# A change to a kernel

A Trainium2 kernel in Tile. Each change is traced through the code before it is run; then its result is given, and at the end why.

## The inputs

From the reference program:

~~~python
D_MODEL = 1024
BATCH = 1
SEQ = 1024
DEPTH = 1
CHUNK = 64
Q_BLOCK = 128
POOL_WINDOWS = (2, 4, 8, 16)
N_POOL_GROUPS = len(POOL_WINDOWS)
POOL_GROUP_DIM = D_MODEL // 8
POOL_DIM = N_POOL_GROUPS * POOL_GROUP_DIM
N_HEADS = 8
HEAD_DIM = D_MODEL // 16
V_HEAD_DIM = 2 * HEAD_DIM
QK_DIM = N_HEADS * 2 * HEAD_DIM
V_DIM = N_HEADS * V_HEAD_DIM
IN_DIM = POOL_DIM + 2 * QK_DIM + V_DIM
D_FF = 4 * D_MODEL
N_BRANCHES = 2
EPS = 1e-6
kernel_name = "hybrid_pool_diffattn_gated_encoder"
_drawn_inputs = setup_inputs
def setup_inputs(seed: int = 0) -> dict:
    key = jax.random.key(seed)
    ks = jax.random.split(key, 20)
    f32 = jnp.float32
    def nrm(k, shape, fan_in):
        return jax.random.normal(k, shape, f32) * (fan_in ** -0.5)
    def gain(k, shape):
        return 1.0 + 0.05 * jax.random.normal(k, shape, f32)
    return {
        "x": jax.random.normal(ks[0], (BATCH, SEQ, D_MODEL), f32),
        "g_mix": gain(ks[1], (DEPTH, D_MODEL)),
        "w_in": nrm(ks[2], (DEPTH, D_MODEL, IN_DIM), D_MODEL),
        "w_pool_grp": nrm(ks[3], (DEPTH, N_POOL_GROUPS, POOL_GROUP_DIM, POOL_GROUP_DIM), POOL_GROUP_DIM),
        "pool_scale": gain(ks[4], (DEPTH, POOL_DIM)),
        "g_q": gain(ks[5], (DEPTH, HEAD_DIM)),
        "g_k": gain(ks[6], (DEPTH, HEAD_DIM)),
        "lambda_qk": 0.1 * jax.random.normal(ks[7], (DEPTH, 4, HEAD_DIM), f32),
        "g_sub": gain(ks[8], (DEPTH, V_HEAD_DIM)),
        "w_branch_pool": nrm(ks[9], (DEPTH, POOL_DIM, D_MODEL), POOL_DIM),
        "w_branch_attn": nrm(ks[10], (DEPTH, V_DIM, D_MODEL), V_DIM),
        "w_gate": nrm(ks[11], (DEPTH, D_MODEL, N_BRANCHES * D_MODEL), D_MODEL),
        "b_gate": 0.01 * jax.random.normal(ks[12], (DEPTH, N_BRANCHES * D_MODEL), f32),
        "w_out": nrm(ks[13], (DEPTH, D_MODEL, D_MODEL), D_MODEL),
        "g_ffn": gain(ks[14], (DEPTH, D_MODEL)),
        "w_up": nrm(ks[15], (DEPTH, D_MODEL, D_FF), D_MODEL),
        "w_down": nrm(ks[16], (DEPTH, D_FF, D_MODEL), D_FF),
    }
def setup_inputs(seed=0):
    import zlib
    import numpy as np
    out = dict(_drawn_inputs(seed))
    spreads = {}
    factors = {'pool_scale': 2.671, 'g_q': 2.828, 'g_k': 2.782, 'g_sub': 2.739, 'b_gate': 8.0}
    for name, (base, spread) in spreads.items():
        noise = np.random.default_rng([zlib.crc32(name.encode()), seed]).standard_normal(out[name].shape)
        drawn = base * np.exp(spread * noise) if base else spread * noise
        out[name] = __import__('jax').numpy.asarray(drawn.astype(out[name].dtype))
    for name, factor in factors.items():
        out[name] = (out[name] * factor).astype(out[name].dtype)
    return out
~~~

## The kernel

This version passes the check below.

~~~python
from contextlib import ExitStack
import concourse.bass as bass
import concourse.tile as tile
from concourse import mybir
from concourse.masks import make_identity
from concourse._compat import with_exitstack
F32 = mybir.dt.float32
F32R = mybir.dt.float32r
I32 = mybir.dt.int32
AF = mybir.ActivationFunctionType
ALU = mybir.AluOpType
AX = mybir.AxisListType
PSUM = bass.MemoryType.PSUM
DRAM = bass.MemoryType.DRAM
P = 128
S = 1024
D = 1024
NT = S // P
NK = D // P
H = 8
HD = 64
POOLD = 512
WINDOWS = (2, 4, 8, 16)
EPS = 1e-6
MASKED = 1.0e30
BIG = 3.0e38
UPS = (
    ((0, 0), (1, 0), (0, 1), (1, 1), (2, 0), (2, 1), (3, 0), (3, 1)),
    tuple((i, th) for i in range(4) for th in range(2)),
)
LAST = ((0, 0, 512), (1, 0, 256), (1, 256, 256))
LAMBDA_INIT = 0.2
N_U = 11
N_W = 8
N_RAW = 2
N_V = 6
N_QKVW = 8 * H
N_SC = 8
LAG = 1
FU = 170
START = "x0 g n0 w0 w1 w2u w3u x1 s0p s1 x2 s2p s3 x3"
NX = [int(c) - 2 for c in "01222345"]
LX = [int(c) - 2 for c in "00002233"]
G_DIST = 1
G_COLS = 2
N_YU = 5
N_Q = 3
N_QN = 2
P2ONLY = 0
N_Z = 2
N_S = 2
N_T = 2
N_F = 1
N_FW = 4
N_FR = 2
G_FIRST = 6
G_Z = 13
N_FO = 2
O = "B1 C2 H6 D3 R7 E4 F5 W-2 A0"
ORDER = [(w[0], int(w[1:])) for w in O.split()]
@with_exitstack
def encoder_kernel(
    ctx: ExitStack,
    tc: tile.TileContext,
    x: bass.AP,
    g_mix: bass.AP,
    w_in: bass.AP,
    w_pool_grp: bass.AP,
    pool_scale: bass.AP,
    g_q: bass.AP,
    g_k: bass.AP,
    lambda_qk: bass.AP,
    g_sub: bass.AP,
    w_branch_pool: bass.AP,
    w_branch_attn: bass.AP,
    w_gate: bass.AP,
    b_gate: bass.AP,
    w_out: bass.AP,
    g_ffn: bass.AP,
    w_up: bass.AP,
    w_down: bass.AP,
    out: bass.AP,
):
    nc = tc.nc
    x, out = x[0], out[0]
    w_in, w_gate, w_out = w_in[0], w_gate[0], w_out[0]
    w_branch_pool, w_branch_attn = w_branch_pool[0], w_branch_attn[0]
    w_up, w_down, w_pool_grp = w_up[0], w_down[0], w_pool_grp[0]
    const = ctx.enter_context(tc.tile_pool(name="const", bufs=1))
    hpool = ctx.enter_context(tc.tile_pool(name="hpool", bufs=16))
    wpool = ctx.enter_context(tc.tile_pool(name="wpool", bufs=N_W))
    up = ctx.enter_context(tc.tile_pool(name="up", bufs=N_U))
    rpool = ctx.enter_context(tc.tile_pool(name="rpool", bufs=N_RAW))
    fp = ctx.enter_context(tc.tile_pool(name="fp", bufs=1))
    ps_z = ctx.enter_context(tc.tile_pool(name="ps_z", bufs=N_Z, space=PSUM))
    ps_f = ctx.enter_context(tc.tile_pool(name="ps_f", bufs=N_F, space=PSUM))
    dram = ctx.enter_context(tc.tile_pool(name="dram", bufs=1, space=DRAM))
    def htile(shape, dt, name):
        return hpool.tile(shape, dt, tag="H", name=name)
    def ut(shape, dt, name):
        return up.tile(shape, dt, tag="U", name=name)
    def raw(shape, name):
        return rpool.tile(shape, F32, tag="raw", name=name)
    def f(ap):
        return ap.bitcast(F32)
    def split(hi, lo, src, lo_eng=None):
        nc.scalar.copy(hi, src)
        (lo_eng or nc.vector).tensor_tensor(lo, src, f(hi), op=ALU.subtract)
    def mm3(ps, lhs_hi, lhs_lo, rhs_hi, rhs_lo, first, last):
        nc.tensor.matmul(ps, lhs_hi, rhs_hi, start=first, stop=False)
        nc.tensor.matmul(ps, lhs_hi, rhs_lo, start=False, stop=False)
        nc.tensor.matmul(ps, lhs_lo, rhs_hi, start=False, stop=last)
    wcount = [0]
    def wt(shape, name):
        wcount[0] += 1
        if wcount[0] > N_QKVW and wcount[0] % (N_W + N_FW) < N_FW:
            return fp.tile(shape, F32R, tag="fw", name=name, bufs=N_FW)
        return wpool.tile(shape, F32R, tag="W", name=name)
    def fo_tile(name):
        return fp.tile([P, 528], F32, tag="fo", name=name, bufs=N_FO)
    def fr_tile(shape, name):
        return fp.tile(shape, F32, tag="fr", name=name, bufs=N_FR)
    def fu_tile(name):
        return fp.tile([P, S], F32, tag="fu", name=name)
    def load_cols(src, c0, name, nk=NK):
        rw = raw([P, nk, P], f"r{name}")
        nc.sync.dma_start(rw, src[0 : nk * P, c0 : c0 + P].rearrange("(kk p) c -> p kk c", p=P))
        ws = []
        for j in range(0, nk, 4):
            w = wt([P, 2, 4, P], f"w{name}_{j}")
            split(w[:, 0], w[:, 1], rw[:, j : j + 4, :], nc.gpsimd)
            ws.append(w)
        return ws
    def load_cols2(src, c0, name):
        rw = raw([P, 4, 2 * P], f"r{name}")
        nc.sync.dma_start(rw, src[0 : 4 * P, c0 : c0 + 2 * P].rearrange("(kk p) c -> p kk c", p=P))
        ws = []
        for j in range(2):
            w = wt([P, 2, 4, P], f"w{name}_{j}")
            split(w[:, 0], w[:, 1], rw[:, :, j * P : (j + 1) * P], nc.gpsimd)
            ws.append([w])
        return ws
    def load_rows(src, r0, c0, name):
        rw = raw([P, 2, 512], f"r{name}")
        nc.sync.dma_start(rw, src[r0 : r0 + 2 * P, c0 : c0 + 512].rearrange("(kk p) c -> p kk c", p=P))
        ws = []
        for j in range(2):
            w = wt([P, 2, 512], f"w{name}_{j}")
            split(w[:, 0], w[:, 1], rw[:, j, :], nc.gpsimd)
            ws.append(w)
        return ws
    def proj_T(ps, ws, rhs, th, nk=NK):
        for k in range(nk):
            w = ws[k // 4]
            r_hi, r_lo = rhs(k, th)
            mm3(ps, w[:, 0, k % 4, :], w[:, 1, k % 4, :], r_hi, r_lo, k == 0, k == nk - 1)
        return ps
    def load_split(src, r0, name, tile_fn, scale=None):
        rw = raw([P, S], f"r{name}")
        nc.sync.dma_start(rw, src[r0 : r0 + P, :])
        if scale is not None:
            rb, row = scale
            nc.sync.dma_start(rb, row.partition_broadcast(P))
            nc.vector.scalar_tensor_tensor(rw, rw, gs, rb, op0=ALU.mult, op1=ALU.mult)
        ts = []
        for th in range(2):
            t = tile_fn([P, 2, 512], F32R, f"{name}_{th}")
            split(t[:, 0, :], t[:, 1, :], rw[:, th * 512 : (th + 1) * 512])
            ts.append(t)
        return ts
    def gate(gts, c):
        for gt, c0, c1 in gts:
            nc.sync.dma_start(gt, g_dram[c * P : (c + 1) * P, c0:c1])
            nc.scalar.activation(gt, gt, AF.Sigmoid, bias=zero)
    def whole(g):
        return [(g, 0, S)], [g[:, 0:512], g[:, 512:S]]
    def pair(t):
        return t[:, 0, :], t[:, 1, :]
    def branch_pool(d, ws, gts, gp, ps_fn):
        gate(gts, d)
        m = htile([P, S], F32, f"mp{d}")
        for th in range(2):
            ps = proj_T(ps_fn(f"bp{d}_{th}"), ws, lambda k, th: pair(ypT[k][th]), th, nk=4)
            nc.vector.tensor_tensor(m[:, th * 512 : (th + 1) * 512], ps, gp[th], op=ALU.mult)
        mp.append(m)
    identf = const.tile([P, P], F32, name="identf")
    make_identity(nc, identf)
    mhalf = const.tile([P, NT], F32, name="mhalf")
    nc.gpsimd.memset(mhalf, -0.5)
    ones = const.tile([P, P], F32R, name="ones")
    nc.gpsimd.memset(f(ones), 1.0)
    inv = const.tile([P, 16], F32, name="inv")
    for i in range(16):
        nc.gpsimd.memset(inv[:, i : i + 1], 1.0 / (i + 1))
    cols = const.tile([P, 32], F32, name="cols")
    gs = const.tile([P, 1], F32, name="gs")
    zero = const.tile([P, 1], F32, name="zero")
    y_dram = dram.tile([D, S], F32, name="y_dram")
    r_dram = dram.tile([H, S], F32, name="r_dram")
    p_dram = dram.tile([POOLD, S], F32, name="p_dram")
    g_dram = dram.tile([2 * D, S], F32, name="g_dram")
    def rsq(dst, ss, n, c):
        nc.vector.tensor_scalar(dst, ss, c, EPS, op0=ALU.mult, op1=ALU.add)
        nc.gpsimd.tensor_tensor(dst, dst, mhalf[:, :n], op=ALU.pow)
    def norm_transpose(xt, gb, t, dst, hn, small, banks, halves=False):
        th, c0 = t // 4, (t % 4) * P
        ss = small.tile([P, 1], F32, tag="ss", name=f"ss{t}", bufs=2)
        rs = small.tile([P, 1], F32, tag="rs", name=f"rs{t}", bufs=2)
        if halves:
            s1 = small.tile([P, 1], F32, tag="ss1", name=f"ss1{t}")
            nc.scalar.activation(hn[:, 0:512], xt[:, 0:512], AF.Square, accum_out=ss)
            nc.vector.tensor_tensor_reduce(
                out=hn[:, 512:D], in0=xt[:, 512:D], in1=xt[:, 512:D],
                scale=1.0, scalar=D * EPS, op0=ALU.mult, op1=ALU.add, accum_out=s1,
            )
            nc.vector.tensor_scalar(rs, s1, ss, 1.0 / D, op0=ALU.add, op1=ALU.mult)
            nc.gpsimd.tensor_tensor(rs, rs, mhalf[:, 0:1], op=ALU.pow)
        else:
            nc.scalar.activation(hn, xt, AF.Square, accum_out=ss)
            rsq(rs, ss, 1, 1.0 / D)
        for j in range(2):
            js = slice(j * 512, (j + 1) * 512)
            nc.vector.scalar_tensor_tensor(hn[:, js], xt[:, js], rs, gb[:, js], op0=ALU.mult, op1=ALU.mult)
            trp, trtag = banks[j % len(banks)]
            ps = trp.tile([P, 512], F32, tag=trtag, name=f"hps{t}_{j}")
            for i in range(4):
                k = 4 * j + i
                nc.tensor.transpose(ps[:, i * P : (i + 1) * P], hn[:, k * P : (k + 1) * P], identf)
            for i in range(2):
                kp = 2 * j + i
                src = ps[:, i * 256 : (i + 1) * 256].rearrange("p (a b) -> p a b", a=2)
                split(dst[kp, th, 0][:, :, c0 : c0 + P], dst[kp, th, 1][:, :, c0 : c0 + P], src)
    def alloc_T(tile_fn, prefix, th):
        return {
            (kp, th, hl): tile_fn([P, 2, 512], F32R, f"{prefix}{kp}_{th}_{hl}")
            for kp in range(NK // 2)
            for hl in range(2)
        }
    with ExitStack() as ph:
        sp = ph.enter_context(tc.tile_pool(name="sp", bufs=1))
        ps_s = ph.enter_context(tc.tile_pool(name="ps_s", bufs=N_S, space=PSUM))
        ps_o = ph.enter_context(tc.tile_pool(name="ps_o", bufs=1, space=PSUM))
        ps_t = ph.enter_context(tc.tile_pool(name="ps_t", bufs=N_T, space=PSUM))
        def s1(shape, dt, name, tag, bufs=1):
            return sp.tile(shape, dt, tag=tag, name=name, bufs=bufs)
        xs = {}
        def utf(shape, name):
            return ut(shape, F32, name)
        def kv_tiles(h):
            K = [ut([P, 2, 512], F32R, f"K{h}_{i}") for i in range(2)]
            V = [ut([P, 4, 2, P], F32R, f"V{h}_{i}") for i in range(2)]
            KV[h] = (K, V)
        def load_x(t):
            xs[t] = ut([P, D], F32, f"x{t}")
            for c in range(0, D, 512 if t == 0 else D):
                e = c + 512 if t == 0 else D
                nc.sync.dma_start(xs[t][:, c:e], x[t * P : (t + 1) * P, c:e])
        w_qkv = w_in[:, POOLD:].rearrange("(kk p) (s c) -> p kk s c", p=P, s=3)
        Wh = {}
        raws = {}
        def load_w(h, kp, raw_fn=raw):
            rw = raw_fn([P, 2, 384], f"rqkv{h}_{kp}")
            for i in range(2):
                nc.sync.dma_start(
                    rw[:, i, :].rearrange("p (s c) -> p s c", s=3),
                    w_qkv[:, 2 * kp + i, :, h * P : (h + 1) * P],
                )
            raws[h, kp] = rw
        def norm_x(t):
            if t % 4 == 0:
                hT.update(alloc_T(htile, "hT", t // 4))
            if FU >> t & 1:
                hn = fu_tile(f"hn{t}")
            else:
                hn = ut([P, D], F32, f"hn{t}")
            banks = [(ps_t, "tr"), (ps_s, "sc")][: 2 if t < N_SC else 1]
            norm_transpose(xs.pop(t), gmb, t, hT, hn, sp, banks, t == 0)
        def split_w(h, kp, eng):
            rw = raws.pop((h, kp))
            for i in range(2):
                w = wt([P, 2, 384], f"wqkv{h}_{2 * kp + i}")
                split(w[:, 0, :], w[:, 1, :], rw[:, i, :], eng)
                Wh.setdefault(h, []).append(w)
        KV = {}
        hT = {}
        gmb = None
        for w in START.split():
            if w[0] == "x":
                load_x(int(w[1]))
            elif w[0] == "n":
                norm_x(int(w[1]))
            elif w[0] == "w":
                load_w(0, int(w[1]), utf if w[2:] else raw)
            elif w[0] == "s":
                split_w(0, int(w[1]), nc.gpsimd if w[2:] else nc.vector)
            elif w[0] == "g":
                gmb = ut([P, D], F32, "gmb")
                nc.sync.dma_start(gmb, g_mix[0].partition_broadcast(P))
        rows = sp.tile([32, P], F32, name="rows")
        nc.gpsimd.memset(rows, 0.0)
        nc.sync.dma_start(rows[0:16, :], b_gate[0].rearrange("(r p) -> r p", p=P))
        nc.sync.dma_start(rows[16:20, :], pool_scale[0].rearrange("(r p) -> r p", p=P))
        nc.sync.dma_start(rows[20:21, :], g_sub)
        gqk = sp.tile([P, 2, HD], F32, name="gqk")
        nc.sync.dma_start(gqk[:, 0, :], g_q[0].partition_broadcast(P))
        nc.sync.dma_start(gqk[:, 1, :], g_k[0].partition_broadcast(P))
        lqk = s1([P, 4, HD], F32, "lqk", "oq")
        nc.sync.dma_start(lqk, lambda_qk[0].partition_broadcast(P))
        dist = sp.tile([P, S], F32, name="dist")
        def distances():
            di = ut([P, S], I32, "di")
            nc.gpsimd.iota(di, pattern=[[-1, S]], base=S - P, channel_multiplier=1)
            nc.scalar.activation(dist, di, AF.Abs)
            nc.gpsimd.memset(dist[0:64, S - 64 : S], MASKED)
        def columns():
            cols_ps = ps_t.tile([P, 512], F32, tag="tr", name="cols_ps")
            nc.tensor.transpose(cols_ps[:, 0:32], rows, identf[0:32, 0:32])
            nc.vector.tensor_copy(cols, cols_ps[:, 0:32])
            nc.vector.tensor_scalar(gs, cols[:, 20:21], 1.0 - LAMBDA_INIT, None, op0=ALU.mult)
        def small_params():
            nc.vector.scalar_tensor_tensor(
                gg, gqk[:, 0, :], HD ** -0.5, gqk[:, 1, :], op0=ALU.mult, op1=ALU.mult
            )
            nc.vector.tensor_tensor(lp, lqk[:, 0:4:2, :], lqk[:, 1:4:2, :], op=ALU.mult)
            nc.vector.tensor_reduce(ls, lp, axis=AX.X, op=ALU.add)
            nc.scalar.activation(ls, ls, AF.Exp)
            nc.vector.scalar_tensor_tensor(
                nlam, ls[:, 1:2], -LAMBDA_INIT, ls[:, 0:1], op0=ALU.add, op1=ALU.subtract
            )
        gg = sp.tile([P, HD], F32, name="gg")
        lp = sp.tile([P, 2, HD], F32, name="lp")
        ls = sp.tile([P, 2], F32, name="ls")
        nlam = sp.tile([P, 1], F32, name="nlam")
        st = {}
        ATs = {}
        Zs = {}
        SS = {}
        gghs = {}
        def head_start(h):
            gghs[h] = sp.tile([P, HD], F32, tag="ggh", name=f"ggh{h}", bufs=2)
            nc.gpsimd.tensor_scalar(gghs[h], gg, -(2.0 ** (h + 1)), None, op0=ALU.mult)
            kv_tiles(h)
            Zs[h] = sp.tile([P, 2, NT], F32, tag="Z", name=f"Z{h}", bufs=2)
            SS[h] = sp.tile([P, NT], F32, tag="SS", name=f"SS{h}", bufs=2)
        def stage_qkv(h, t):
            th, c0 = t // 4, (t % 4) * P
            z = ps_z.tile([P, 512], F32, tag="z", name=f"z{h}_{t}")
            st[h, t] = {"z": z}
            for k in range(NK):
                l_hi = hT[k // 2, th, 0][:, k % 2, c0 : c0 + P]
                l_lo = hT[k // 2, th, 1][:, k % 2, c0 : c0 + P]
                w = Wh[h][k]
                mm3(z[:, 0:384], l_hi, l_lo, w[:, 0, :], w[:, 1, :], k == 0, k == NK - 1)
                yield
        def stage_prep(h, t):
            th = t // 4
            V, ggh = KV[h][1], gghs[h]
            z = st[h, t]["z"]
            sq = s1([P, 256], F32, f"sq{h}_{t}", "sq")
            ms = sp.tile([P, 4], F32, tag="ms", name=f"ms{h}_{t}", bufs=3)
            nc.scalar.activation(sq, z[:, 0:256], AF.Square)
            nc.vector.tensor_reduce(ms, sq.rearrange("p (a b) -> p a b", a=4), axis=AX.X, op=ALU.add)
            rsq(ms, ms, 4, 1.0 / HD)
            split(V[th][:, t % 4, 0, :], V[th][:, t % 4, 1, :], z[:, 256:384])
            qn = s1([P, 4, HD], F32, f"qn{h}_{t}", "qn", N_QN)
            nc.vector.tensor_tensor(
                qn,
                z[:, 0:256].rearrange("p (a b) -> p a b", a=4),
                ms.unsqueeze(2).broadcast_to([P, 4, HD]),
                op=ALU.mult,
            )
            nc.gpsimd.tensor_tensor(
                qn[:, 2:4, :], qn[:, 2:4, :], ggh.unsqueeze(1).broadcast_to([P, 2, HD]), op=ALU.mult
            )
            st[h, t] = {"qn": qn}
            yield
        def stage_qkT(h, t):
            th, c0 = t // 4, (t % 4) * P
            K, qn = KV[h][0][th], st[h, t]["qn"]
            tr = ps_t.tile([P, 512], F32, tag="tr", name=f"tk{h}_{t}")
            for i in range(2):
                nc.tensor.transpose(
                    tr[:, i * P : (i + 1) * P], qn[:, 2 * i : 2 * i + 2, :].rearrange("p a b -> p (a b)"), identf
                )
            Q = sp.tile([P, 2, 2, P], F32R, tag="Q", name=f"Q{h}_{t}", bufs=N_Q)
            halves = (slice(0, HD), slice(HD, P))
            for m in range(2):
                own, other = halves[m], halves[1 - m]
                q, k = tr[own, 0:P], tr[own, P : 2 * P]
                k_hi, q_hi = K[own, m, c0 : c0 + P], Q[own, m, 0, :]
                nc.scalar.copy(k_hi, k)
                nc.vector.tensor_tensor(K[other, m, c0 : c0 + P], k, f(k_hi), op=ALU.subtract)
                nc.scalar.copy(q_hi, q)
                nc.vector.tensor_tensor(Q[other, m, 0, :], q, f(q_hi), op=ALU.subtract)
                nc.vector.tensor_tensor(Q[own, m, 1, :], q, f(q_hi), op=ALU.subtract)
                nc.scalar.copy(Q[other, m, 1, :], q)
            st[h, t]["Q"] = Q
            yield
        def stage_scores(h, t):
            K, Q = KV[h][0], st[h, t]["Q"]
            n = (t + 1) * P
            if t < 4:
                sb = ut([P, 2, 512], F32, f"s{h}_{t}")
                s = [sb[:, 0, :], sb[:, 1, :]]
            else:
                s = [ut([P, S], F32, f"s{h}_{t}_{i}") for i in range(2)]
            nm = sp.tile([P, 2, 2], F32, tag="nm", name=f"nm{h}_{t}", bufs=3)
            Z = Zs[h]
            o0 = S - P - P * t
            for i in range(2):
                last = None
                for c in range(0, n, 512):
                    w = min(512, n - c)
                    sc = ps_s.tile([P, 512], F32, tag="sc", name=f"sc{h}_{t}_{i}_{c}")
                    rhs = K[c // 512][:, i, 0:w]
                    dst = sc[:, 0:w]
                    if w == P:
                        rhs = rhs.unsqueeze(1).broadcast_to([P, 2, P])
                        dst = sc[:, 0 : 2 * P].rearrange("p (a b) -> p a b", a=2)
                    nc.tensor.matmul(dst, Q[:, i, 0, :], rhs, start=True, stop=False)
                    nc.tensor.matmul(dst, Q[:, i, 1, :], rhs, start=False, stop=True)
                    acc = nm[:, i, c // 512 : c // 512 + 1]
                    nc.vector.tensor_tensor_reduce(
                        out=s[i][:, c : c + w], in0=sc[:, 0:w], in1=dist[:, o0 + c : o0 + c + w],
                        scale=2.0 ** -(h + 1), scalar=BIG if last is None else last,
                        op0=ALU.add, op1=ALU.min, accum_out=acc,
                    )
                    last = acc
                    if c + 512 < n:
                        yield
                nc.scalar.activation(
                    s[i][:, 0:n], s[i][:, 0:n], AF.Exp, bias=last, scale=-1.0, accum_out=Z[:, i, t : t + 1]
                )
                if i == 0:
                    yield
            cf = sp.tile([P, 1], F32, tag="cf", name=f"cf{h}_{t}", bufs=3)
            nc.vector.reciprocal(cf, Z[:, 1, t : t + 1])
            nc.vector.scalar_tensor_tensor(cf, cf, Z[:, 0, t : t + 1], nlam, op0=ALU.mult, op1=ALU.mult)
            nc.vector.scalar_tensor_tensor(
                s[0][:, 0:n], s[1][:, 0:n], cf, s[0][:, 0:n], op0=ALU.mult, op1=ALU.add
            )
            if (h, t) == (H - 1, NT - 1):
                nc.vector.tensor_scalar(zero, Z[:, 1, t : t + 1], 0.0, None, op0=ALU.mult)
            st[h, t]["a"] = s[0]
            yield
        def new_AT(h, p):
            views, groups = {}, []
            for j in range(0, 2 * p + 2, 4):
                if 2 * p + 2 - j >= 4:
                    hi = ut([P, 4, 256], F32R, f"AT{h}_{p}_{j}h")
                    lo = ut([P, 4, 256], F32R, f"AT{h}_{p}_{j}l")
                else:
                    b = ut([P, 2, 2, 256], F32R, f"AT{h}_{p}_{j}")
                    hi, lo = b[:, 0], b[:, 1]
                groups.append((hi, lo))
                for i in range(min(4, 2 * p + 2 - j)):
                    views[j + i] = (hi[:, i, :], lo[:, i, :])
            for v in views[2 * p + 1]:
                nc.gpsimd.memset(f(v[:, 0:P]), 0.0)
            ATs[h, p] = (views, groups)
        def stage_aT(h, t):
            p, qc = t // 2, (t % 2) * P
            if t % 2 == 0:
                new_AT(h, p)
            groups = ATs[h, p][1]
            a = st[h, t]["a"]
            for j in range((t + 4) // 4):
                nb = min(4, t + 1 - 4 * j)
                ta = ps_t.tile([P, 512], F32, tag="tr", name=f"ta{h}_{t}_{j}")
                for i in range(nb):
                    nc.tensor.transpose(
                        ta[:, i * P : (i + 1) * P], a[:, (4 * j + i) * P : (4 * j + i + 1) * P], identf
                    )
                src = ta[:, 0 : nb * P].rearrange("p (a b) -> p a b", a=nb)
                hi, lo = groups[j]
                split(hi[:, 0:nb, qc : qc + P], lo[:, 0:nb, qc : qc + P], src)
                if j == (t + 4) // 4 - 1:
                    del st[h, t]
                yield
        def stage_pv(h, p):
            V, views = KV[h][1], ATs.pop((h, p))[0]
            po = ps_o.tile([P, 512], F32, tag="o", name=f"po{h}_{p}")
            nkt = 2 * p + 2
            for kt in range(nkt):
                v = V[kt // 4]
                mm3(
                    po[:, 0:256], v[:, kt % 4, 0, :], v[:, kt % 4, 1, :],
                    views[kt][0], views[kt][1], kt == 0, kt == nkt - 1,
                )
                if kt % 2 and kt < nkt - 1:
                    yield
            oS = s1([P, 256], F32, f"oS{h}_{p}", "oS", 2)
            oq = s1([P, 256], F32, f"oq{h}_{p}", "oq")
            nc.scalar.activation(oq, po[:, 0:256], AF.Square)
            nc.scalar.copy(oS, po[:, 0:256])
            nc.scalar.dma_start(y_dram[h * P : (h + 1) * P, p * 256 : (p + 1) * 256], oS)
            oqs = s1([P, 2, 256], F32R, f"oqs{h}_{p}", "oqs")
            split(oqs[:, 0, :], oqs[:, 1, :], oq)
            st[h, p, "o"] = (po, oq, oqs)
            yield
        def stage_ssq(h, p):
            po, oq, oqs = st.pop((h, p, "o"))
            nc.tensor.matmul(po[:, 256:512], ones, oqs[:, 0, :], start=True, stop=False)
            nc.tensor.matmul(po[:, 256:512], ones, oqs[:, 1, :], start=False, stop=True)
            for i in range(2):
                nc.vector.tensor_tensor_reduce(
                    out=oq[:, i * P : (i + 1) * P], in0=po[:, 256 + i * P : 256 + (i + 1) * P], in1=identf,
                    scale=1.0, scalar=0.0, op0=ALU.mult, op1=ALU.add,
                    accum_out=SS[h][:, 2 * p + i : 2 * p + i + 1],
                )
            yield
        def stage_norm(h):
            rz = sp.tile([P, NT], F32, tag="rz", name=f"rz{h}")
            r = sp.tile([P, NT], F32, tag="r", name=f"r{h}")
            nc.vector.reciprocal(rz, Zs[h][:, 0, :])
            nc.vector.tensor_tensor(r, SS[h], rz, op=ALU.mult)
            nc.vector.tensor_tensor(r, r, rz, op=ALU.mult)
            nc.vector.tensor_scalar(r, r, 1.0 / P, EPS, op0=ALU.mult, op1=ALU.add)
            nc.gpsimd.tensor_tensor(r, r, mhalf, op=ALU.pow)
            nc.gpsimd.tensor_tensor(r, r, rz, op=ALU.mult)
            tr = ps_t.tile([P, 512], F32, tag="tr", name=f"trr{h}")
            nc.tensor.transpose(tr[0:NT, 0:P], r, identf)
            rT = sp.tile([NT, P], F32, tag="rT", name=f"rT{h}")
            nc.scalar.copy(rT, tr[0:NT, 0:P])
            nc.scalar.dma_start(r_dram[h].rearrange("(t q) -> t q", q=P), rT)
            yield
        small_params()
        N = H * NT
        def stage(w, g):
            h, t = divmod(g, NT)
            if w == "A":
                if t == 0:
                    head_start(h)
                yield from stage_qkv(h, t)
            elif w == "B":
                yield from stage_prep(h, t)
            elif w == "C":
                yield from stage_qkT(h, t)
            elif w == "D":
                yield from stage_scores(h, t)
            elif w == "E":
                yield from stage_aT(h, t)
            elif w == "F" and t % 2:
                yield from stage_pv(h, t // 2)
            elif w == "H" and t % 2:
                yield from stage_ssq(h, t // 2)
            elif w == "R" and t == NT - 1:
                yield from stage_norm(h)
            elif w == "W" and t == 0 and h:
                for kp in range(NK // 2):
                    load_w(h, kp)
                    split_w(h, kp, nc.gpsimd)
        for g in range(-2, N + 8):
            for t in range(4, NT):
                if LX[t] == g:
                    load_x(t)
            for t in range(1, NT):
                if NX[t] == g:
                    norm_x(t)
            if g == G_DIST:
                distances()
            if g == G_COLS:
                columns()
            gens = {}
            for tok in ORDER:
                if tok not in gens:
                    i = g - tok[1]
                    gens[tok] = stage(tok[0], i) if 0 <= i < N else iter(())
                next(gens[tok], None)
            for gen in gens.values():
                for _ in gen:
                    pass
    def fill_w(src, c0, name):
        ws = []
        for j in range(2):
            rw = fr_tile([P, 4, P], f"fr{name}_{j}")
            nc.sync.dma_start(
                rw, src[j * 512 : (j + 1) * 512, c0 : c0 + P].rearrange("(kk p) c -> p kk c", p=P)
            )
            w = fp.tile([P, 2, 4, P], F32R, tag="fw", name=f"fw{name}_{j}", bufs=N_FW)
            split(w[:, 0], w[:, 1], rw, nc.gpsimd)
            ws.append(w)
        return ws
    nb = [0]
    def spare_bank(name):
        nb[0] += 1
        pool, tag = (ps_f, "f") if nb[0] % 3 == 0 else (ps_z, "z")
        return pool.tile([P, 512], F32, tag=tag, name=name)
    def fill_bank(name):
        return ps_f.tile([P, 512], F32, tag="f", name=name)
    def fill_proj(ws, th, name, bank_fn=fill_bank):
        ps = bank_fn(name)
        for k in range(NK):
            w = ws[k // 4]
            mm3(
                ps, w[:, 0, k % 4, :], w[:, 1, k % 4, :],
                hT[k // 2, th, 0][:, k % 2, :], hT[k // 2, th, 1][:, k % 2, :], k == 0, k == NK - 1,
            )
        return ps
    def pool_group(g):
        win = WINDOWS[g]
        ws = fill_w(w_in, g * P, f"pool{g}")
        rg = fr_tile([P, P], f"rgrp{g}")
        nc.sync.dma_start(rg, w_pool_grp[g])
        wg = fp.tile([P, 2, P], F32R, tag="wg", name=f"wgrp{g}")
        split(wg[:, 0, :], wg[:, 1, :], rg, nc.gpsimd)
        u = fu_tile(f"u{g}")
        for th in range(2):
            ps = fill_proj(ws, th, f"u{g}_{th}")
            nc.scalar.copy(u[:, th * 512 : (th + 1) * 512], ps)
            n0 = 16 * th
            src = u[:, 512 * th - n0 : 512 * (th + 1)]
            n = 512 + n0
            cur, sh = src, 1
            while sh < win:
                nxt = fo_tile(f"sum{g}_{th}_{sh}")
                nc.gpsimd.tensor_copy(nxt[:, 0:sh], cur[:, 0:sh])
                nc.vector.tensor_tensor(nxt[:, sh:n], cur[:, sh:n], cur[:, 0 : n - sh], op=ALU.add)
                cur = nxt
                sh *= 2
            e = 0
            if th == 0:
                e = win - 1
                nc.vector.tensor_tensor(cur[:, 0:e], cur[:, 0:e], inv[:, 0:e], op=ALU.mult)
                nc.vector.tensor_tensor(cur[:, 0:e], cur[:, 0:e], src[:, 0:e], op=ALU.subtract)
            e += n0
            nc.vector.scalar_tensor_tensor(
                cur[:, e:n], cur[:, e:n], 1.0 / win, src[:, e:n], op0=ALU.mult, op1=ALU.subtract
            )
            m = fp.tile([P, 2, 512], F32R, tag="mx", name=f"mix{g}_{th}")
            split(m[:, 0, :], m[:, 1, :], cur[:, n0:n])
            yield
            ps = ps_f.tile([P, 512], F32, tag="f", name=f"yp{g}_{th}")
            mm3(ps, wg[:, 0, :], wg[:, 1, :], m[:, 0, :], m[:, 1, :], True, True)
            yp = fo_tile(f"yps{g}_{th}")
            nc.scalar.activation(yp[:, 0:512], ps, AF.Copy, scale=cols[:, 16 + g : 17 + g])
            nc.scalar.dma_start(p_dram[g * P : (g + 1) * P, th * 512 : (th + 1) * 512], yp[:, 0:512])
    def gate_cols(c):
        ws = fill_w(w_gate, c * P, f"gate{c}")
        for th in range(2):
            ps = fill_proj(ws, th, f"g{c}_{th}", spare_bank if c >= G_Z else fill_bank)
            fo = fo_tile(f"go{c}_{th}")
            nc.scalar.activation(fo[:, 0:512], ps, AF.Identity, bias=cols[:, c : c + 1])
            nc.scalar.dma_start(g_dram[c * P : (c + 1) * P, th * 512 : (th + 1) * 512], fo[:, 0:512])
            yield
    def gates():
        for c in range(2 * NK - 2):
            yield from gate_cols(c)
        for gen in [gate_cols(c) for c in (2 * NK - 2, 2 * NK - 1)] * 2:
            next(gen)
            yield
    gate_units = gates()
    for _ in range(G_FIRST):
        next(gate_units)
    for g in range(4):
        for _ in pool_group(g):
            next(gate_units)
    for _ in gate_units:
        pass
    if P2ONLY:
        return
    vpool = ctx.enter_context(tc.tile_pool(name="vpool", bufs=N_V))
    pb = ctx.enter_context(tc.tile_pool(name="pb", bufs=5, space=PSUM))
    nbank = [0]
    def vt(shape, dt, name):
        return vpool.tile(shape, dt, tag="V", name=name)
    def bank(name):
        nbank[0] += 1
        i = nbank[0] % 8
        if i < 5:
            return pb.tile([P, 512], F32, tag="b", name=name)
        return (ps_f if i == 6 else ps_z).tile([P, 512], F32, tag="f" if i == 6 else "z", name=name)
    def tmp(name):
        nbank[1] += 1
        return fr_tile([P, 512], name) if nbank[1] % 2 else fo_tile(name)[:, 0:512]
    nbank.append(0)
    ypT = [load_split(p_dram, g * P, f"ypT{g}", htile) for g in range(4)]
    mp, yT, ws_bp = [], [], []
    for d in range(NK):
        if d % 2 == 0:
            ws_bp = load_cols2(w_branch_pool, d * P, f"bp{d}")
        gp = [tmp(f"gp{d}_{th}") for th in range(2)]
        branch_pool(d, ws_bp[d % 2], [(gp[0], 0, 512), (gp[1], 512, S)], gp, bank)
        rb = fu_tile(f"rb{d}") if d % 2 else ut([P, S], F32, f"rb{d}")
        yT.append(load_split(y_dram, d * P, f"yT{d}", ut if d < N_YU else vt, (rb, r_dram[d])))
    mT = {}
    for d in range(NK):
        ws = load_cols(w_branch_attn, d * P, f"ba{d}")
        ga = fu_tile(f"ga{d}") if d % 2 else ut([P, S], F32, f"ga{d}")
        gate(whole(ga)[0], NK + d)
        for th in range(2):
            hs = slice(th * 512, (th + 1) * 512)
            ps = proj_T(bank(f"ba{d}_{th}"), ws, lambda k, th: pair(yT[k][th]), th)
            mg = tmp(f"mg{d}_{th}")
            nc.vector.tensor_tensor(mg, ps, ga[:, hs], op=ALU.mult)
            nc.gpsimd.tensor_tensor(mg, mg, mp[d][:, hs], op=ALU.add)
            t = htile([P, 2, 512], F32R, f"mT{d}_{th}")
            split(t[:, 0, :], t[:, 1, :], mg)
            mT[d, th] = t
    y = [None] * NT
    def out_proj(ws, t, dh):
        th, c0 = t // 4, (t % 4) * P
        if y[t] is None:
            y[t] = fu_tile("y0") if t == 0 else (vt if t > 1 else ut)([P, D], F32, f"y{t}")
            nc.sync.dma_start(y[t], x[t * P : (t + 1) * P, :])
        ps = bank(f"op{t}_{dh}")
        for d in range(NK):
            mm3(
                ps, mT[d, th][:, 0, c0 : c0 + P], mT[d, th][:, 1, c0 : c0 + P],
                ws[d][:, 0, :], ws[d][:, 1, :], d == 0, d == NK - 1,
            )
        ys = y[t][:, dh * 512 : (dh + 1) * 512]
        nc.vector.tensor_tensor(ys, ps, ys, op=ALU.add)
    h2T = {}
    gfb = ut([P, D], F32, "gfb")
    nc.scalar.dma_start(gfb, g_ffn[0].partition_broadcast(P))
    def w_out_half(dh, tag):
        ws = []
        for d in range(0, NK, 2):
            ws += load_rows(w_out, d * P, dh * 512, f"o{tag}_{d}")
        return ws
    late = []
    def late_norm():
        if late:
            t = late.pop(0)
            if t % 4 == 0:
                h2T.update(alloc_T(htile if t else ut, "h2T", t // 4))
            norm_transpose(y[t], gfb, t, h2T, ut([P, D], F32, f"hm{t}"), fp, [(pb, "b")])
    for th, dh in ((0, 0), (0, 1), (1, 1), (1, 0)):
        if (th, dh) != (1, 1):
            ws = w_out_half(dh, f"{th}{dh}")
        for t in range(4 * th, 4 * th + 4):
            out_proj(ws, t, dh)
            if dh != th:
                late.append(t)
            if len(late) > LAG or dh == th:
                late_norm()
    while len(late) > 1:
        late_norm()
    def h2_rhs(k, th):
        return h2T[k // 2, th, 0][:, k % 2, :], h2T[k // 2, th, 1][:, k % 2, :]
    NC = w_up.shape[1] // 512
    for c in range(NC):
        uT = {}
        ws_up = {}
        for i, th in UPS[c > 0]:
            ff = 4 * c + i
            if i not in ws_up:
                ws_up[i] = load_cols(w_up, ff * P, f"up{ff}")
            ps = proj_T(bank(f"up{ff}_{th}"), ws_up[i], h2_rhs, th)
            rl = tmp(f"rl{ff}_{th}")
            nc.scalar.activation(rl, ps, AF.Relu)
            nc.gpsimd.tensor_tensor(rl, rl, rl, op=ALU.mult)
            ut_fn = ut if (2 * ff + th) % 5 == 4 else htile
            uT[i, th] = ut_fn([P, 2, 512], F32R, f"uT{ff}_{th}")
            split(uT[i, th][:, 0, :], uT[i, th][:, 1, :], rl)
            if c == 0 and (i, th) == (0, 0):
                late_norm()
        ws = {}
        for i in range(0, 4, 2):
            for dh in range(2):
                a, b = load_rows(w_down, (4 * c + i) * P, dh * 512, f"dn{4 * c + i}_{dh}")
                ws[i, dh], ws[i + 1, dh] = a, b
        for t in range(NT):
            th, c0 = t // 4, (t % 4) * P
            for dh, o, n in ((0, 0, 512), (1, 0, 512)) if (c, t) != (NC - 1, NT - 1) else LAST:
                ps = bank(f"dn{c}_{t}_{dh}_{o}")[:, 0:n]
                for i in range(4):
                    mm3(
                        ps, uT[i, th][:, 0, c0 : c0 + P], uT[i, th][:, 1, c0 : c0 + P],
                        ws[i, dh][:, 0, o : o + n], ws[i, dh][:, 1, o : o + n], i == 0, i == 3,
                    )
                c1 = dh * 512 + o
                ys = y[t][:, c1 : c1 + n]
                nc.vector.tensor_tensor(ys, ps, ys, op=ALU.add)
                if c == NC - 1:
                    nc.sync.dma_start(out[t * P : (t + 1) * P, c1 : c1 + n], ys)
_INS = [
    "x", "g_mix", "w_in", "w_pool_grp", "pool_scale", "g_q", "g_k", "lambda_qk", "g_sub",
    "w_branch_pool", "w_branch_attn", "w_gate", "b_gate", "w_out", "g_ffn", "w_up", "w_down",
]
_OUTS = [((1, 1024, 1024), "float32")]
def kernel(**inputs):
    import numpy as _np
    import concourse.bacc as _bacc
    import concourse.tile as _tile
    from concourse import mybir as _mybir
    from concourse.bass_utils import run_bass_kernel_spmd as _run
    nc = _bacc.Bacc("TRN2", target_bir_lowering=False, num_devices=1)
    arrays, args = {}, []
    for name in _INS:
        a = _np.ascontiguousarray(inputs[name])
        arrays[f"in_{name}_dram"] = a
        args.append(nc.dram_tensor(f"in_{name}_dram", a.shape, _mybir.dt.from_np(a.dtype), kind="ExternalInput").ap())
    for i, (shape, dtype) in enumerate(_OUTS):
        dt = _mybir.dt.from_np(_np.dtype(dtype))
        args.append(nc.dram_tensor(f"out_{i}_dram", shape, dt, kind="ExternalOutput").ap())
    with _tile.TileContext(nc, schedule_with_timeline_sim=True) as tc:
        encoder_kernel(tc, *args)
    r = _run(nc, [arrays], core_ids=[0])
    got = tuple(r.results[0][f"out_{i}_dram"] for i in range(len(_OUTS)))
    return got[0]
~~~

## The check

Each version is built for the chip and then run in the instruction-level simulator with its race detector on. The run must end, and the outputs must be finite and agree with the reference within bounds. A version can fail by a data race, a semaphore race, a deadlock, NaN or inf, wrong values, a read of memory that it has not written, or a refusal by the build. The simulator fills memory that was never written with NaN and refuses most reads of bytes that still belong to an earlier tile. Tile gives a tile its slot at its first write; tiles of one tag take their slots in the order in which the code first writes them, while other ready work may be reordered; a deadlock over slots is found when the kernel is built. The race detector takes semaphore waits and drains, with what follows from them, as order. Queue order serves between TensorE's matmuls and transposes, except in the row-tile case below; on another engine it does not order a compute instruction's write after an earlier compute instruction's read, whatever the distance. It also counts as data races, when nothing orders them, two engines on one PSUM bank and 32-partition quadrant, reads included; two matmuls from different row tiles of one tiling mode into one bank and quadrant; and two Pool instructions in which different Q7 cores both read or both write the same 16 partitions, the cores being counted from each operand's start partition. A wait on an engine's compute instruction covers its earlier compute instructions. Most reads of SBUF or PSUM bytes last written under another tensor's name are refused, padding included.

## Change 1, to the kernel above

~~~diff
--- before.py
+++ after.py
@@ -674,10 +674,11 @@
         nbank[1] += 1
         return fr_tile([P, 512], name) if nbank[1] % 2 else fo_tile(name)[:, 0:512]
     nbank.append(0)
+    ws_bp = load_cols2(w_branch_pool, 0, "bp0")
     ypT = [load_split(p_dram, g * P, f"ypT{g}", htile) for g in range(4)]
-    mp, yT, ws_bp = [], [], []
+    mp, yT = [], []
     for d in range(NK):
-        if d % 2 == 0:
+        if d % 2 == 0 and d:
             ws_bp = load_cols2(w_branch_pool, d * P, f"bp{d}")
         gp = [tmp(f"gp{d}_{th}") for th in range(2)]
         branch_pool(d, ws_bp[d % 2], [(gp[0], 0, 512), (gp[1], 512, S)], gp, bank)
@@ -725,7 +726,11 @@
             t = late.pop(0)
             if t % 4 == 0:
                 h2T.update(alloc_T(htile if t else ut, "h2T", t // 4))
-            norm_transpose(y[t], gfb, t, h2T, ut([P, D], F32, f"hm{t}"), fp, [(pb, "b")])
+            if t % 2:
+                hm = fp.tile([P, D], F32, tag="fw", name=f"hm{t}", bufs=N_FW)
+            else:
+                hm = ut([P, D], F32, f"hm{t}")
+            norm_transpose(y[t], gfb, t, h2T, hm, fp, [(pb, "b")])
     for th, dh in ((0, 0), (0, 1), (1, 1), (1, 0)):
         if (th, dh) != (1, 1):
             ws = w_out_half(dh, f"{th}{dh}")
~~~

### Trace

1. Diff in order.
 - Hunk 1a adds `ws_bp = load_cols2(w_branch_pool, 0, "bp0")` ahead of the `ypT` loads; it touches tag `raw` (2 slots) and `wt` tiles.
 - Hunk 1b drops `ws_bp` from the list initialisation, and the guard becomes `d % 2 == 0 and d`.
 - Hunk 2 gives odd-`t` `hm` a `[P, D]` F32 tile in pool `fp`, tag `fw`, bufs 4; even `t` stays in tag `U`.

2. Hunk 1: does d = 0 or d = 1 lose its weights? For d = 0 the guard is false and `ws_bp[0]` comes from the early load; d = 1 uses `ws_bp[1]`; d = 2, 4, 6 load as before. `load_split` takes its tiles from `htile`, never `wt`, so the `wt` numbering is unchanged. The raw order is now bp0, ypT0..3, each raw tile read by its own splits only, with nothing held across. This part closes.

3. Hunk 2, size and legality. A `fw` tile `[P, 2, 4, P]` at 4 bytes is 4096 bytes per partition, and `[P, D]` F32 is also 4096, so the tag does not grow. `hm` is written by `nc.scalar.activation(hn, xt, AF.Square, accum_out=ss)` and by VectorE, then read by transposes, all in SBUF. The Trainium skill's SBUF page lets all engines read SBUF and all but TensorE write it. No fault here.

4. Who else holds `fw`? `wt` uses it when `wcount[0] > N_QKVW and wcount[0] % (N_W + N_FW) < N_FW`, that is count mod 12 below 4 after 64.
 - QKV: 8 heads × 8 tiles gives counts 1..64.
 - `load_cols2`: 4 calls × 2 gives 65..72.
 - `load_cols` for `ba`: 8 × 2 gives 73..88.
 - `w_out_half` makes 8 per call: set A (0,0) 89..96, set B (0,1) 97..104, set C (1,0) 105..112.
 - In `fw`: 96 from A; 97, 98, 99 from B; 108, 109, 110, 111 from C, which are d = 3..6.

5. Trips of `late_norm`, with LAG = 1.
 - (0,0): `late` is empty, so nothing runs.
 - (0,1): t = 1 pops 0, t = 2 pops 1, t = 3 pops 2, leaving [3].
 - (1,1): t = 4 pops 3, then `late` is empty.
 - (1,0): t = 4 leaves [4]; t = 5 pops 4; t = 6 pops 5; t = 7 pops 6.

6. Is `hm1` blocked? At that point `fw` holds 96..99. Tile 96 has its last reader in `out_proj(A, 3, 0)`, already written earlier in the code, so its slot becomes free. `hm1` takes it and releases it after its transposes.

7. Is `hm3` blocked? Set B still holds 97..99 for t = 4..7 of (1,1), but the slot of `hm1` is free. `hm3` fits in it. Then C's 108..111 need four slots: that of `hm3`, plus those of 97..99 after `out_proj(B, 7, 1)`. None of those depends on C, so this closes as well.

8. Is `hm5` blocked? It is taken after `out_proj(ws, 6, 0)` and before `out_proj(ws, 7, 0)`. The four `fw` slots hold 108..111, and every call reads `ws[d][:, 0, :]` for all eight d, so none is released until the matmuls of `op7_0` have read d = 3..6. The first write of `hm5`, the Square, therefore waits for `op7_0`.

9. Can `op7_0` run ahead of `hm5`? Ready work may be reordered, so this rests on its PSUM tag. Calls of `bank`: branch pool 16, `ba` 16, then out_proj (0,0) 33..36, (0,1) 37..40, (1,1) 41..44, (1,0) 45..48. `op7_0` is call 48, and 48 % 8 = 0, so `if i < 5` picks `pb`, tag `b`.

10. The norm for t = 5 passes `[(pb, "b")]`, so `hps5_0` and `hps5_1` are tag `b` tiles written in the code before `op7_0`. Tiles of one tag get their first writes in code order, so `op7_0` cannot take a bank until the transposes of `hm5` have written `hps5_0` and `hps5_1`. Five banks do not help, since order and not space binds.

11. The cycle: `hm5` needs an `fw` slot; the slot needs `op7_0` to finish; `op7_0` must follow `hps5`; `hps5` reads `hm5`. Every link is fixed by counts, not by timing.

12. Remaining place: `hm7` comes in the first up-projection trip, after set C's last reader; it adds nothing that is met earlier.

13. Weighing: hunk 1 is sound, and `hm1` and `hm3` fit. `hm5` closes a slot cycle on every schedule, expected to be found when the kernel is built, before any value is computed.

Verdict before the run: it deadlocks (chance of passing: 4 in 100).

### Result

The version deadlocked.

~~~text
DeadlockException: Deadlock detected!
Tile rdn0_0_10656 (needed by I-10657, InstDMACopy from kernel.py::145) is waiting for a slot of tag 'raw' of pool 'rpool' (bufs=2); all of that tag's slots are held by rup2_10516, rup3_10586.
Tile wup2_0_10518 (needed by I-10519, InstTensorCopy from kernel.py::107) is waiting for a slot of tag 'W' of pool 'wpool' (bufs=8); all of that tag's slots are held by wo10_0_0_10130, wo10_0_1_10133, wo10_2_0_10138, wo10_6_1_10157, wup0_0_10352, wup0_4_10355, wup1_0_10417, wup1_4_10420.
Tile hm5_10272 (needed by I-10275, InstActivation from kernel.py::219) is waiting for a slot of tag 'fw' of pool 'fp' (bufs=4); all of that tag's slots are held by wo10_2_1_10141, wo10_4_0_10146, wo10_4_1_10149, wo10_6_0_10154.
If the tiles on a line above must be live at the same time, raise bufs= for their tag or give some of them another tag.
  line 803, in kernel: with _tile.TileContext(nc, schedule_with_timeline_sim=True) as tc:
~~~

## Trying a fix

Steps 8 to 11 found it: `hm5_10272` waits on tag 'fw' (bufs=4), held by `wo10_2_1`, `wo10_4_0`, `wo10_4_1`, `wo10_6_0`, counts 108..111. A repair must give `hm5` a slot that needs no `op7_0`; tag U supplies one, and `hm1`, `hm3`, `hm7` keep 'fw'.

~~~diff
--- before.py
+++ after.py
@@ -727,5 +727,5 @@
             if t % 4 == 0:
                 h2T.update(alloc_T(htile if t else ut, "h2T", t // 4))
-            if t % 2:
+            if t % 2 and t != 5:
                 hm = fp.tile([P, D], F32, tag="fw", name=f"hm{t}", bufs=N_FW)
             else:
~~~

`hm5` now waits in tag U only for `hm4`, whose transposes precede it. U holds eight `h2T` tiles, `gfb` and `y1`, so one of 11 slots remains, as in the passing kernel. `hm7` now reaches 'fw' for the first time: it follows `op7_0` and precedes counts 120..123, so it should fit. The residual risk is a slot order hidden behind the first deadlock, which the counts make small. Chance of passing: 89 in 100.

The patched version passed the check.

The run confirms that the patched version builds and passes, with `hm7` in `fw`; it was not run on a chip. The patch cures the fault and gives up one of four moved tiles. "A repair must give `hm5` a slot that needs no `op7_0`" is too strong: popping t = 5 after `out_proj(ws, 7, 0)` would also break the cycle.

## Why change 1 failed

Tiles of one tag are first written in the order in which the code writes them. That rule comes from the check's statement. The message prints no line for tag `b`, so that link of the cycle, `op7_0` behind `hps5_0` and `hps5_1`, follows from the rule and from step 9's count, not from a printed line. Before the change, `hm` lay in tag `U`, which holds no `w_out` weights, so the slot of `hm5` did not depend on `op7_0`.

On a chip. The build stops while the instructions are being ordered, so no program exists and nothing reaches a chip.

The trace in hindsight. The forecast before the run was right, and steps 8 to 11 decided it. Step 4's recount of 108 to 111 as d = 3 to 6 matches the four printed holders, and step 8's "the Square" matches the waiting `InstActivation`. Step 5's pops and step 9's call 48 recount correctly.

The failing message does not list `hm1` or `hm3` among the waiting tiles, and the patched version passes with both in `fw`, as steps 6 and 7 expected. It also keeps the early `ws_bp` load of step 2 and has `hm7` in `fw`, as step 12 allowed.

To carry over. When a temporary moves into a tag that also carries longer-lived tiles, here weights, list which of them hold its slots at that point, and check whether their last reader comes later in code and is itself ordered behind the temporary's consumers, by data or through the order of a tag, here a PSUM tag.
